# A change to a kernel

A Trainium2 kernel in raw Bass. Each change is traced through the code before it is run; then its result is given, and at the end why.

## The inputs

From the reference program:

~~~python
D_MODEL = 1024
BATCH = 1
SEQ = 256
DEPTH = 1
CHUNK = 64
GMLP_BLOCK = 128
GMLP_GROUPS = 4
GMLP_WIDTH = D_MODEL
GMLP_GROUP_DIM = GMLP_WIDTH // GMLP_GROUPS
SB_HEADS = 16
SB_HEAD_DIM = 64
SB_WIDTH = SB_HEADS * SB_HEAD_DIM
SB_QBLOCK = 128
D_FF = 2816
N_BRANCHES = 2
D_IN = 2 * GMLP_WIDTH + 3 * SB_WIDTH + N_BRANCHES * D_MODEL
EPS = 1e-6
DEPTH_2 = 2
N_MIXERS = 4
HEAD_DIM = 128
GLA_HEADS = 4
GLA_DK = D_MODEL // 2 // GLA_HEADS
GLA_DV = D_MODEL // GLA_HEADS
GLA_GATE_RANK = 16
GLA_GATE_NORMALIZER = 16.0
GLA_COLS = (GLA_HEADS * GLA_DK, GLA_HEADS * GLA_DK, GLA_HEADS * GLA_DV, GLA_HEADS * GLA_DV, GLA_GATE_RANK)
MOBA_HEADS = D_MODEL // HEAD_DIM
MOBA_BLOCK = 256
MOBA_TOPK = 3
MOBA_QCHUNK = 16
MOBA_COLS = (D_MODEL, D_MODEL, D_MODEL)
ROPE_THETA = 500000.0
ROPE_DIM = HEAD_DIM // 4
NEG_INF = -1e30
GDN_HEADS = D_MODEL // HEAD_DIM
GDN_DK = HEAD_DIM
GDN_WIDTH = GDN_HEADS * GDN_DK
GDN_CONV = 4
HGRN_HEADS = 8
HGRN_F_DIM = 128
def setup_inputs(seed=0):
    out = dict(first_inputs(seed))
    for name, value in second_inputs(seed + 1).items():
        if name != "x":
            out[name + "_2"] = value
    return out
def setup_inputs(seed=0):
    import zlib
    import numpy as np
    out = dict(_drawn_inputs(seed))
    spreads = {}
    factors = {'b_gate': 5.086,
     'gmlp_ln_g': 4.105,
     'gmlp_ln_b': 3.698,
     'ff2_norm': 2.933,
     'gla_b_gk_2': 8.0,
     'gla_norm_g_2': 8.0}
    for name, (base, spread) in spreads.items():
        noise = np.random.default_rng([zlib.crc32(name.encode()), seed]).standard_normal(out[name].shape)
        drawn = base * np.exp(spread * noise) if base else spread * noise
        out[name] = __import__('jax').numpy.asarray(drawn.astype(out[name].dtype))
    for name, factor in factors.items():
        out[name] = (out[name] * factor).astype(out[name].dtype)
    return out
~~~

## The kernel

This version passes the check below. Parts that the changes do not touch are left out, as marked.

~~~python
from contextlib import ExitStack
import numpy as np
import concourse.bass as bass
from concourse import mybir
F32 = mybir.dt.float32
FR = mybir.dt.float32r
I32 = mybir.dt.int32
ALU = mybir.AluOpType
ACT = mybir.ActivationFunctionType
AX = mybir.AxisListType.X
P = 128
D = 1024
FF = 2816
NR = 5
NS = 6
# ... lines 16 to 25 left out
def turn_pieces():
    rest, parts = 0.15915494309189533577, []
    for shift in (15, 28, 41, 54):
        part = np.floor(rest * 2.0 ** shift + 0.5) / 2.0 ** shift
# ... lines 30 to 36 left out
def build(nc, x, ff1_norm, ff1_w_gate, ff1_w_up, ff1_w_down, mix_norm, w_in, b_gate, gmlp_ln_g, gmlp_ln_b,
# ... lines 38 to 41 left out
    with ctx:
        sems = {}
        def S(name):
            if name not in sems:
                sems[name] = ctx.enter_context(nc.semaphore("s_" + name))
            return sems[name]
# ... lines 48 to 51 left out
        wh = sb("wh", [P, NS, 1024], FR)
        wl = sb("wl", [P, NS, 1024], FR)
        X = sb("X", [P, 2, D])
        XTH = sb("XTH", [P, 8, 256], FR)
        XTL = sb("XTL", [P, 8, 256], FR)
        gbc = sb("gbc", [P, D])
        bbc = sb("bbc", [P, D])
        SC = sb("SC", [P, 4, 512])
        ident = sb("ident", [P, P])
# ... lines 61 to 68 left out
        ps = ctx.enter_context(nc.psum_tensor("ps", [P, 8, 512], F32))
# ... lines 70 to 78 left out
        gcol = st[:, 72:80]
# ... lines 80 to 190 left out
        def wh_of(j):
            return wh[:, place[j], :] if place[j] < NS else wh2[:, place[j] - NS, :]
        def wl_of(j):
            return wl[:, place[j], :] if place[j] < NS else wl2[:, place[j] - NS, :]
# ... lines 195 to 209 left out
        def bank_of(name, t):
            return 2 * (blocks[name][0] % 2) + t
# ... lines 212 to 247 left out
        for half in range(2):
# ... lines 249 to 257 left out
        for half in range(2):
# ... lines 259 to 263 left out
        for key in (("la", 0), ("la", 1), "dec"):
# ... lines 265 to 271 left out
        for half in range(2):
# ... lines 273 to 286 left out
        plan_aux_h("f4")
        def aux_bank(key):
            return aux_table[key][0]
        def filled(key):
            return S("filled"), aux_table[key][1]
        def emptied(key):
            sem, count = aux_table[key][3]
            return S(sem), count
        def high(key):
            return S(f"hi{aux_table[key][0]}"), aux_table[key][4]
        def aux4(key):
            return ps[:, aux_bank(key), :].rearrange("p (k n) -> p k n", k=4)
        def rows(t):
            return slice(t * P, (t + 1) * P)
        def cols(half):
            return slice(512 * half, 512 * half + 512)
        def hsl(half):
            return slice(4 * half, 4 * half + 4)
        SCALED = (1, 2, 3)
        def load_chunk(e, j):
            src, n, width, k0 = chunks[j]
            if j >= NR:
                e.wait_ge(S("wl"), j - NR + 1)
            e.dma_start(raw[:, j % NR, 0:n * width].rearrange("p (k n) -> p k n", k=n), src).then_inc(
                S(f"raw{j % NR}"), 16)
        def sp_program(e):
            def load_half(j, h):
# ... lines 314 to 322 stand in the diff
            e.dma_start(X[:, 1, :], x[0, P:2 * P, :]).then_inc(S("x1"), 16)
            for j in range(HALVES, len(chunks)):
                load_chunk(e, j)
            for t in range(2):
                for h in range(2):
                    e.wait_ge(S(f"xg{t}{h}"), 7)
                    e.dma_start(out[0, rows(t), cols(h)], X[:, t, cols(h)]).then_inc(S("stored"), 16)
            e.wait_ge(S("stored"), 64)
        pe_seen = {"fills": 0}
        def pe_last_fill(key, ins):
            pe_seen["fills"] += 1
            assert aux_table[key][1] == pe_seen["fills"], key
            ins.then_inc(S("filled"), 1)
        def pe_wait_free(e, key):
            for sem, count in filter(None, aux_table[key][2]):
                e.wait_ge(S(sem), count)
        def pe_turn(e, key, srcs):
            pe_wait_free(e, key)
            for i, src in enumerate(srcs):
                ins = e.transpose(ps[:, aux_bank(key), i * P:(i + 1) * P], src, ident[:, :])
            pe_last_fill(key, ins)
        def pe_turn_x(e, stage, t, half):
            key = ("x", stage, t, half)
            if stage == 1:
                e.wait_ge(S("x1" if t else f"x0{half}"), 16)
            else:
                e.wait_ge(S(f"xg{t}{half}"), stage - 1)
            if stage in SCALED[1:]:
                pe_turn(e, key, [SC[:, 2 * t + half, rows(i)] for i in range(4)])
            else:
                pe_turn(e, key, [X[:, t, half * 512 + i * P:half * 512 + (i + 1) * P] for i in range(4)])
        def wait_parts(key_of):
            def wait(e, part, t, kt):
                if kt % 4 == 0:
                    if part == "h":
                        e.wait_ge(*high(key_of(t, kt // 4)))
                    else:
                        e.wait_ge(*emptied(key_of(t, kt // 4)))
            return wait
        def wait_x(stage):
# ... lines 363 to 376 stand in the diff
            o = ps[:, bank_of(name, t), 0:width]
            if k0 == 0 and ev_count[name, t] > 1:
                e.wait_ge(S(f"ev{bank_of(name, t)}"), ev_count[name, t] - 1)
            for c in range(n):
                kt, w = k0 + c, slice(c * width, (c + 1) * width)
                if t == 0 and j < HALVES:
                    e.wait_ge(S("wh" if c else "wh_first"), j + 1)
                elif t == 0 and c == 0:
                    e.wait_ge(S("wh"), j + 1)
                if wait:
                    wait(e, "h", t, kt)
                e.matmul(o, lh[:, kt, rows(t)], high[:, w], start=kt == 0, stop=False)
                if t == 0 and j < HALVES:
                    e.wait_ge(S("wl" if c else "wl_first"), j + 1)
                elif t == 0 and c == 0:
                    e.wait_ge(S("wl"), j + 1)
                e.matmul(o, lh[:, kt, rows(t)], low[:, w], start=False, stop=False)
            for c in range(n):
                kt, w = k0 + c, slice(c * width, (c + 1) * width)
                if wait:
                    wait(e, "l", t, kt)
                ins = e.matmul(o, ll[:, kt, rows(t)], high[:, w], start=False, stop=kt == kts - 1)
            if t == 1:
                ins.then_inc(S("used"), 1)
            elif j == end - 1:
                ins.then_inc(S("mm0"), 1)
        def pe_gemm(e, name, lh, ll, wait=None, tail=0):
            b, at, end, width, kts = blocks[name]
            tail = min(tail, end - at)
            for j in range(at, end - tail):
                for t in range(2):
                    yield t, j - at
                    pe_products(e, name, t, j, lh, ll, wait)
                yield None
            if tail:
                for t in range(2):
                    for j in range(end - tail, end):
                        yield t, j - at
                        pe_products(e, name, t, j, lh, ll, wait)
                yield None
        def pe_plain(e, name, lh, ll, wait=None, tail=0, side=()):
            for now in pe_gemm(e, name, lh, ll, wait, tail):
                if now is None:
# ... lines 420 to 425 stand in the diff
        def pe_last(e, name, lh, ll, stage, wait=None, tail=4):
            b, at, end, width, kts = blocks[name]
            for now in pe_gemm(e, name, lh, ll, wait, tail):
                if now == (1, end - at - 1) and stage in FIRST:
                    for t, h in FIRST[stage]:
                        pe_turn_x(e, stage, t, h)
                yield now
        def pe_ffn(e, f, stage, halves):
            HH, HL, SG, HB = ffn_tiles[f]
            def turn_h(cb, n):
                for t in range(2):
                    e.wait_ge(*ev(f"{f}u{512 * cb}", t))
                    pe_turn(e, ("h", f, cb, t), [HB[:, (2 * cb + t) % 4, rows(k)] for k in range(n // P)])
            wait_h = wait_parts(lambda t, cb: ("h", f, cb, t))
            before = None
            for cb, (c0, n) in enumerate(CBS):
                if cb == 0:
                    pe_first(e, f"{f}g0", stage, halves)
                else:
                    for i, now in enumerate(pe_gemm(e, f"{f}g{c0}", XTH, XTL)):
                        if now == (0, 1):
                            turn_h(*before)
                pe_plain(e, f"{f}u{c0}", XTH, XTL)
                before = (cb, n)
            for now in pe_gemm(e, f"{f}d0", HH, HL, wait_h):
                if now == (0, 1):
                    turn_h(*before)
            for now in pe_last(e, f"{f}d1", HH, HL, stage + 1, None, 5):
                if now == (0, 1) and f == "f1":
                    for t, h in EARLY:
                        pe_turn_x(e, 2, t, h)
        def pe_mixer(e):
            done = set()
            e.wait_ge(S("const"), CONSTS)
            def run(name, lh=XTH, ll=XTL, wait=None, tail=0, side=()):
                pe_plain(e, name, lh, ll, wait, tail, side)
# ... lines 462 to 466 left out
            def mix(half):
                for t in range(2):
                    key = ("mix", t, half)
                    pe_wait_free(e, key)
                    e.wait_ge(*emptied("ws"))
# ... lines 472 to 477 left out
            def turn_ya(half):
                for t in range(2):
                    e.wait_ge(*emptied(("mix", t, half)))
# ... lines 481 to 492 left out
            def attention():
# ... lines 494 to 516 left out
                def scores(k):
                    key, m = ("z", k), k % 2
                    pe_wait_free(e, key)
                    e.wait_ge(*emptied(("qk", k)))
# ... lines 521 to 568 left out
            def wait_yb(e, part, t, kt):
                if t == 0:
                    e.wait_ge(S("yh" if part == "h" else "yl"), kt + 1)
# ... lines 572 to 576 left out
            for now in pe_gemm(e, "wb0", YBH, YBL, wait_yb):
# ... lines 578 to 587 left out
            for now in pe_gemm(e, "wo0", YAH, YAL, wait_parts(lambda t, half: ("m", t, half)), 4):
# ... lines 589 to 594 left out
        def pe_gla(e):
# ... lines 596 to 600 left out
            e.wait_ge(S(f"ev{bank_of('low', 0)}"), ev_count["low", 0] - 1)
            e.wait_ge(S("wl"), at + 1)
# ... lines 603 to 613 left out
            def gates():
                yield
                for t in range(2):
                    key = ("la", t)
                    pe_wait_free(e, key)
# ... lines 619 to 625 left out
                pe_wait_free(e, "dec")
# ... lines 627 to 636 left out
                for t in range(2):
                    for tag, sums in (("cum", cumL), ("suf", sufL)):
                        pe_wait_free(e, (tag, t))
# ... lines 640 to 647 left out
                def head_scores(h):
                    key = ("st", h)
                    pe_wait_free(e, key)
                    if h == 0:
                        for t in range(2):
                            e.wait_ge(*emptied(("qdt", t)))
                            e.wait_ge(*emptied(("kit", t)))
# ... lines 655 to 666 left out
                    pe_wait_free(e, key)
# ... lines 668 to 674 left out
                def head_out(h):
# ... lines 676 to 679 left out
                    e.wait_ge(*emptied(("kv", h)))
# ... lines 681 to 707 left out
            for now in pe_gemm(e, "go0", GTH, GTL, wait_parts(lambda t, half: ("o", t, half)), 2):
# ... lines 709 to 712 left out
        def pe_moba(e):
            done, pt, ot = set(), set(), set()
            def heads():
# ... lines 716 to 721 left out
                for i in range(8 + 1):
                    if i < 8:
                        m, key = i % 2, ("mz", i)
                        pe_wait_free(e, key)
                        e.wait_ge(*emptied(("mqk", i)))
# ... lines 727 to 743 left out
            def values():
                for h0 in range(0, 8, 2):
# ... lines 746 to 753 left out
                    for h in range(h0, h0 + 2):
                        e.wait_ge(*emptied(("mpt", h)))
# ... lines 756 to 762 left out
            def wait_ot(e, part, t, kt):
                if kt % 2 == 0 and t == 0:
                    e.wait_ge(S("vh" if part == "h" else "vl"), kt // 2 + 1)
            side = []
            pe_first(e, "mq0", 6, LAST[6])
            pe_plain(e, "mk0", XTH, XTL)
            done.add("mk0")
            side.append(heads())
            for name in ("mq1", "mk1", "mv0", "mv1"):
                pe_plain(e, name, XTH, XTL, side=side)
# ... lines 773 to 775 left out
            for now in pe_gemm(e, "mo0", OTH, OTL, wait_ot):
                if now is None:
                    advance(side)
                else:
                    while not {2 * now[1], 2 * now[1] + 1} <= ot:
                        advance(side)
            for now in pe_last(e, "mo1", OTH, OTL, 7):
                if now is None:
                    advance(side)
# ... lines 785 to 799 stand in the diff
            pe_gla(e)
            pe_ffn(e, "f3", 5, LAST[5])
            pe_moba(e)
            pe_ffn(e, "f4", 7, LAST[7])
        def act_program(e):
            at_chunk = {"next": 0, "step": 0, "own": 0, "rows": 0, "squares": None}
            def own(ins):
# ... lines 807 to 809 left out
            def high_to(last):
                while at_chunk["next"] <= min(last, len(chunks) - 1):
# ... lines 812 to 816 left out
                    e.activation(wh_of(j)[:, 0:m], raw[:, j % NR, 0:m], ACT.Copy).then_inc(S("wh"), 1)
# ... lines 818 to 841 left out
                    yield None
            def no_readout(name, tail=0, side=()):
                for t in block(name, tail):
                    if t is None:
                        advance(side)
            def split(key, dst, src):
                e.wait_ge(*filled(key))
                e.activation(dst, src, ACT.Copy).then_inc(high(key)[0], 1)
            def high_x(key, k):
                return e.activation(XTH[:, k, rows(key[2])], aux4(key)[:, k % 4, :], ACT.Copy, scale=gcol[:, k:k + 1])
            def split_x(stage, t, half):
                key = ("x", stage, t, half)
                if stage == 1:
                    e.wait_ge(*filled(key))
                    for k in range(4 * half, 4 * half + 4):
                        turned = high_x(key, k)
                    turned.then_inc(high(key)[0], 1)
                    return
                split(key, XTH[:, hsl(half), rows(t)], aux4(key))
            def squares(t, half, *updated):
# ... lines 862 to 864 left out
                at_chunk["rows"] += half
                ins = e.activation(SQ, X[:, t, cols(half)], ACT.Square, accum_out=ss[:, 2 * t + half:2 * t + half + 1])
                if half == 0:
                    at_chunk["squares"] = (S("act"), own(ins))
                else:
                    ins.then_inc(S("sq"), 1)
                    at_chunk["squares"] = (S("sq"), at_chunk["rows"])
# ... lines 872 to 876 left out
            def ffn(f, stage, halves, rs_stage, side):
                HH, HL, SG, HB = ffn_tiles[f]
                left = list(halves)
                def split_h(cb, n):
                    for t in range(2):
                        key = ("h", f, cb, t)
                        m = n // P
                        split(key, HH[:, 4 * cb:4 * cb + m, rows(t)], aux4(key)[:, 0:m, :])
                before = None
                for cb, (c0, n) in enumerate(CBS):
                    name = f"{f}g{c0}"
                    steps = 0
                    for t in block(name, 4 if cb == 0 else 0):
                        if t is None:
                            if cb > 0 and steps == 0:
                                split_h(*before)
                            steps += 1
                            advance(side)
                            continue
                        if cb == 0 and t == 0:
                            while left:
                                split_x(stage, *left.pop(0))
                            if f == "f1":
                                for r in range(2):
                                    for h in range(2):
                                        squares(r, h, S("x1" if r else f"x0{h}"), 16)
                        e.wait_ge(*product(name, t))
                        if cb > 0:
                            e.wait_ge(*ev(f"{f}u{CBS[cb - 1][0]}", t))
                        if rs_stage:
                            e.wait_ge(S(f"rs{t}"), rs_stage)
                        e.activation(SG[:, t, 0:n], ps[:, bank_of(name, t), 0:n], ACT.Silu,
                                     scale=rs[:, t:t + 1] if rs_stage else 1.0).then_inc(ev(name, t)[0], 1)
# ... lines 910 to 933 left out
            def rotary():
                ang, a2, a1, a0, al, acc, pr, rd = [a[:, :, :] for a in rot]
                e.wait_ge(S("turns"), 1)
                e.activation(a1, pr, ACT.Sin, scale=6.2831854820251465).then_inc(S("sin"), 1)
                e.wait_ge(S("turns"), 2)
                e.activation(a0, a2, ACT.Sin, scale=6.2831854820251465).then_inc(S("cos"), 1)
            def rotary_steps():
                for _ in range(11):
                    yield
                rotary()
            def mixer():
                done = set()
                def plain(name, dst, half, side):
                    for t in block(name):
                        if t is None:
                            advance(side)
                        elif t == 0:
                            e.wait_ge(*product(name, t))
                            e.activation(dst[:, t, cols(half)], ps[:, bank_of(name, t), :], ACT.Copy,
                                         scale=rs[:, t:t + 1]).then_inc(ev(name, t)[0], 1)
                    done.add(name)
                def gelu(name, dst, half, t):
                    e.wait_ge(*product(name, t))
                    e.activation(dst[:, t, cols(half)], ps[:, bank_of(name, t), :], ACT.Gelu,
                                 scale=rs[:, t:t + 1]).then_inc(ev(name, t)[0], 1)
# ... lines 959 to 974 left out
                for t in block("u0"):
                    if t is not None:
                        if t == 0:
                            e.wait_ge(*emptied("ws"))
# ... lines 979 to 988 left out
                for t in block("q0"):
# ... lines 990 to 993 left out
                    elif t == 0:
                        e.wait_ge(*product("q0", 0))
                        e.activation(Q[:, 0, cols(0)], ps[:, bank_of("q0", 0), :], ACT.Copy,
                                     scale=rs[:, 0:1]).then_inc(ev("q0", 0)[0], 1)
# ... lines 998 to 1000 left out
                def attention():
                    def copy_pair(k):
# ... lines 1003 to 1005 left out
                        e.activation(QK[:, k % 2, :], ps[:, aux_bank(("qk", k)), :], ACT.Copy).then_inc(
# ... lines 1007 to 1009 left out
                    for k in range(8 + 1):
# ... lines 1011 to 1027 left out
                        if k < 8:
                            if k > 0:
                                e.wait_ge(S("spl"), k)
                            e.wait_ge(*emptied(("z", k)))
# ... lines 1032 to 1043 left out
                        if k < 8:
# ... lines 1045 to 1047 left out
                            e.activation(SPH[:, :], SP_, ACT.Copy).then_inc(S("sph"), 1)
                        more()
                        yield
                        if k > 0:
                            e.wait_ge(S("y"), k)
                            e.activation(YBH[:, k - 1, :], ps[:, 7, 0:256], ACT.Copy).then_inc(S("yh"), 1)
# ... lines 1054 to 1092 left out
            def gla():
                done = set()
                def copy_first(name, dst, at):
                    e.wait_ge(*product(name, 0))
                    e.activation(dst[:, 0, at], ps[:, bank_of(name, 0), :], ACT.Copy).then_inc(ev(name, 0)[0], 1)
# ... lines 1098 to 1108 left out
                def gates():
                    yield
                    for t in range(2):
                        e.wait_ge(*emptied(("la", t)))
# ... lines 1113 to 1120 left out
                    e.activation(DEC[:, :, :, :].rearrange("p t h c -> p (t h c)"), ps[:, aux_bank("dec"), 0:16],
                                 ACT.Exp).then_inc(emptied("dec")[0], 1)
# ... lines 1123 to 1125 left out
                    for t in range(2):
# ... lines 1127 to 1133 left out
                        e.activation(E1[:, 1, :], ps[:, b, :], ACT.Exp, scale=-1.0).then_inc(
                            emptied(("cum", t))[0], 1)
                        e.wait_ge(*filled(("suf", t)))
                        e.activation(KE[:, t, :], ps[:, b2, :], ACT.Exp).then_inc(emptied(("suf", t))[0], 1)
                        yield
                        for tag, dst in (("qdt", QDT), ("kit", KIT)):
                            e.wait_ge(*filled((tag, t)))
                            e.activation(dst[:, :, rows(t)], aux4((tag, t)), ACT.Copy).then_inc(
                                emptied((tag, t))[0], 1)
                        yield
                    def head_scores(h):
# ... lines 1145 to 1148 left out
                        e.activation(SS[:, m, 0, :], ps[:, aux_bank(("kv", h)), 0:256], ACT.Copy).then_inc(
# ... lines 1150 to 1181 left out
                for half in range(2):
                    name = f"gg{half}"
                    for t in block(name):
                        if t is None:
                            advance(side)
                        else:
                            e.wait_ge(*product(name, t))
                            e.activation(GG[:, t, cols(half)], ps[:, bank_of(name, t), :], ACT.Silu).then_inc(
# ... lines 1190 to 1200 left out
            def moba():
                done, pt, ot = set(), set(), set()
                parts = (slice(0, P), slice(P, 384))
                def copy_first(name, dst, half):
                    e.wait_ge(*product(name, 0))
                    e.activation(dst[:, 0, cols(half)], ps[:, bank_of(name, 0), :], ACT.Copy).then_inc(
                        ev(name, 0)[0], 1)
                def heads():
                    def copy_head(i):
# ... lines 1210 to 1212 left out
                        e.activation(QKT[:, i % 2, :], ps[:, aux_bank(("mqk", i)), :], ACT.Copy).then_inc(
# ... lines 1214 to 1216 left out
                    for i in range(8 + 1):
# ... lines 1218 to 1223 left out
                        if i > 0:
                            key = ("mpt", i - 1)
                            e.wait_ge(*filled(key))
                            e.activation(PT[:, i - 1, :], ps[:, aux_bank(key), 0:384], ACT.Copy).then_inc(
# ... lines 1228 to 1238 left out
                def values():
                    for h0 in range(0, 8, 2):
# ... lines 1241 to 1243 left out
                        e.activation(OTH[:, h0:h0 + 2, :].rearrange("p a n -> p (a n)"), ps[:, 6 + h0 // 2 % 2, :],
                                     ACT.Copy).then_inc(S("vh"), 1)
# ... lines 1246 to 1258 left out
                for name, dst, half in (("mq1", MQ, 1), ("mk1", MK, 1), ("mv0", MV, 0), ("mv1", MV, 1)):
                    for t in block(name):
                        if t is None:
                            advance(side)
                        elif t == 0:
# ... lines 1264 to 1268 left out
                for j in range(at, end):
                    high_to(lead(j - 2, 2 if j > at + 1 else 0))
                    at_chunk["step"] = j
                    for _ in range(2):
# ... lines 1273 to 1275 left out
                for t in block("mo1", 4):
                    if t is None:
                        advance(side)
                    elif t == 1:
                        first_x(7)
                while side:
                    advance(side)
            e.dma_start(SC[0:8, 0, 0:P], ff1_norm[0].rearrange("(k p) -> k p", p=P)).then_inc(S("grow"), 16)
            tables("silu_and_others")
            e.wait_ge(S("gturn"), 1)
            e.activation(gcol, ps[:, 7, 0:8], ACT.Copy).then_inc(S("gcol"), 1)
            e.wait_ge(S("gcol"), 1)
            def high_half(j, h):
                e.wait_ge(S(f"raw{j}" if h else f"raw{j}first"), 16)
                e.activation(wh_of(j)[:, cols(h)], raw[:, j, cols(h)], ACT.Copy).then_inc(S("wh" if h else "wh_first"), 1)
            key = ("x", 1, 0, 0)
            e.wait_ge(*filled(key))
            for k in range(2):
                high_x(key, k).then_inc(S("x_high"), 1)
                high_half(0, k)
            high_x(key, 2)
            high_x(key, 3).then_inc(high(key)[0], 1)
# ... lines 1298 to 1314 left out
        def dve_program(e):
# ... lines 1316 to 1321 left out
            def low_to(last):
                while at_chunk["next"] <= min(last, len(chunks) - 1):
                    j = at_chunk["next"]
                    m = chunks[j][1] * chunks[j][2]
                    e.wait_ge(S("wh"), j + 1)
                    e.tensor_tensor(wl_of(j)[:, 0:m], raw[:, j % NR, 0:m], wh_of(j)[:, 0:m].bitcast(F32),
                                    ALU.subtract).then_inc(S("wl"), 1)
# ... lines 1329 to 1354 left out
                for t in block(name, tail):
                    if t is None:
                        advance(side)
            def product_of(name, t):
                e.wait_ge(*product(name, t))
                return ps[:, bank_of(name, t), 0:blocks[name][3]]
# ... lines 1361 to 1374 stand in the diff
            def first_x(stage):
                for r, h in FIRST.get(stage, ()):
                    low_x(stage, r, h)
            def scaled_x(t, half):
                e.tensor_tensor(SC[:, 2 * t + half, :], X[:, t, cols(half)], gbc[:, cols(half)], ALU.mult).then_inc(
                    S(f"xg{t}{half}"), 1)
# ... lines 1381 to 1384 left out
            def full_rms(t):
                e.wait_ge(S("sq"), 6 + t + 1)
                own(e.tensor_scalar(rs[:, t:t + 1], ss[:, 2 * t:2 * t + 1], ss[:, 2 * t + 1:2 * t + 2], 1.0 / D,
                                    ALU.add, ALU.mult))
# ... lines 1389 to 1392 left out
                for half in range(2):
                    e.scalar_tensor_tensor(X[:, t, cols(half)], X[:, t, cols(half)], rs[:, t:t + 1], gbc[:, cols(half)],
                                           ALU.mult, ALU.mult).then_inc(S(f"xg{t}{half}"), 1)
            def layer_norm(name, t, half, stage):
                e.wait_ge(*ev(name, t))
                own(e.bn_stats(bn[:, t, half, :], X[:, t, cols(half)]))
# ... lines 1399 to 1405 left out
                for h in range(2):
                    own(e.scalar_tensor_tensor(X[:, t, cols(h)], X[:, t, cols(h)], mv[:, t, 0:1], gbc[:, cols(h)],
                                               ALU.subtract, ALU.mult))
# ... lines 1409 to 1411 left out
                for h in range(2):
                    e.scalar_tensor_tensor(X[:, t, cols(h)], X[:, t, cols(h)], rs[:, t:t + 1], bbc[:, cols(h)],
                                           ALU.mult, ALU.add).then_inc(S(f"xg{t}{h}"), 1)
            def residual(name, t, half, stage):
                o = product_of(name, t)
                e.scalar_tensor_tensor(X[:, t, cols(half)], X[:, t, cols(half)], ALPHA, o, ALU.mult, ALU.add).then_inc(
                    ev(name, t)[0], 1)
                layer_norm(name, t, half, stage)
            def ffn(f, stage, halves, side):
# ... lines 1421 to 1428 left out
                for cb, (c0, n) in enumerate(CBS):
# ... lines 1430 to 1439 left out
                    for t in block(name):
# ... lines 1441 to 1445 left out
                        if stage in SCALED:
                            ins = e.scalar_tensor_tensor(dst, o, rs[:, t:t + 1], SG[:, t, 0:n], ALU.mult, ALU.mult)
                        else:
                            ins = e.tensor_tensor(dst, o, SG[:, t, 0:n], ALU.mult)
                        ins.then_inc(ev(name, t)[0], 1)
                    before = (cb, n)
                def down(half, t):
# ... lines 1453 to 1457 left out
                    if f == "f1" and half == 0:
                        for sem in (("x00", "x01") if t == 0 else ("x1",)):
                            e.wait_ge(S(sem), 16)
                    e.scalar_tensor_tensor(X[:, t, cols(half)], o, 0.5, X[:, t, cols(half)], ALU.mult, ALU.add).then_inc(
# ... lines 1462 to 1486 left out
            def rotary():
# ... lines 1488 to 1522 left out
                e.tensor_tensor(pr, acc, rd, ALU.subtract).then_inc(S("turns"), 1)
# ... lines 1524 to 1528 left out
                e.tensor_tensor(a2, acc, rd, ALU.subtract).then_inc(S("turns"), 1)
# ... lines 1530 to 1535 left out
            def mixer():
                done = set()
                def second(name, dst, half):
                    o = product_of(name, 1)
                    e.tensor_scalar(dst[:, 1, cols(half)], o, rs[:, 1:2], None, ALU.mult).then_inc(ev(name, 1)[0], 1)
# ... lines 1541 to 1547 left out
                def group_norms(half, t):
# ... lines 1549 to 1564 left out
                    for i, c in groups:
                        ins = e.scalar_tensor_tensor(VG[:, t, c], VG[:, t, c], LNB[:, i, 0:1], bbc[:, c],
# ... lines 1567 to 1581 left out
                def mixed(half):
                    for t in range(2):
# ... lines 1584 to 1588 left out
                        for g in range(2):
                            gg = 2 * half + g
                            c = slice(256 * gg, 256 * gg + 256)
                            ins = e.scalar_tensor_tensor(U[:, t, c], ps[:, aux_bank(key), 256 * g:256 * g + 256],
# ... lines 1593 to 1731 left out
            def gla():
# ... lines 1733 to 1749 left out
                def gates():
# ... lines 1751 to 1767 left out
                    for t in range(2):
# ... lines 1769 to 1772 left out
                        e.wait_ge(*emptied(("suf", t)))
                        e.wait_ge(*ev("gk", t))
                        e.tensor_tensor(KE[:, t, :], KG[:, t, :], KE[:, t, :], ALU.mult).then_inc(S("ke"), 1)
                        e.wait_ge(S("ke"), t + 1)
                        e.tensor_tensor(KG[:, t, :], KG[:, t, :], E1[:, 1, :], ALU.mult).then_inc(S("ki"), 1)
                        yield
                        yield
                    def head_scores(h):
# ... lines 1781 to 1785 left out
                        e.tensor_scalar(STm[:, m, :, :].rearrange("p a b -> p (a b)"), ps[:, aux_bank(key), 0:P],
                                        BIG, -BIG, ALU.min, ALU.max).then_inc(emptied(key)[0], 1)
                        e.wait_ge(*emptied(key))
                        for t in range(2):
                            for r in (0, 64):
                                ins = e.tensor_tensor(STm[r:r + 64, m, t, :], STm[r:r + 64, m, t, :],
# ... lines 1792 to 1796 left out
                        e.wait_ge(*emptied("dec"))
                        e.scalar_tensor_tensor(SS[:, m, 1, :], SS[:, m, 0, :], DEC[:, 0, h, 1:2], ps[:, 6, 0:256],
                                               ALU.mult, ALU.add).then_inc(S("kv6"), 1)
                        e.wait_ge(S("kv6"), h + 1)
                        e.scalar_tensor_tensor(SS[:, m, 2, :], SS[:, m, 1, :], DEC[:, 1, h, 0:1],
                                               ps[:, aux_bank(key), 256:512], ALU.mult, ALU.add).then_inc(
                            emptied(key)[0], 1)
                    def head_out(h):
# ... lines 1805 to 1808 left out
                        for t in range(2):
                            i = 2 * h + t
                            e.scalar_tensor_tensor(O[:, t, vs], ps[:, 7, 256 * t:256 * t + 256], OS[:, i, 1:2],
                                                   gbc[:, vs], ALU.mult, ALU.mult).then_inc(S("og"), 1)
                    def half_out(half):
                        e.wait_ge(S("og"), 4 * half + 4)
                        for t in range(2):
                            e.wait_ge(*ev(f"gg{half}", t))
                            e.tensor_tensor(O[:, t, cols(half)], O[:, t, cols(half)], GG[:, t, cols(half)],
                                            ALU.mult).then_inc(S("oo"), 1)
# ... lines 1819 to 1855 left out
            def moba():
# ... lines 1857 to 1859 left out
                def copy_second(name, dst, half):
                    o = product_of(name, 1)
                    e.tensor_copy(dst[:, 1, cols(half)], o).then_inc(ev(name, 1)[0], 1)
                def rope(name, dst, half, count):
# ... lines 1864 to 1876 left out
                    for t in range(2):
                        e.tensor_tensor(x1[:, t], r0[:, t], r1[:, t], ALU.subtract)
                        ins = e.tensor_tensor(x2[:, t], r2[:, t], r3[:, t], ALU.add)
                    ins.then_inc(S("rope"), 1)
                def heads():
                    scale = 128.0 ** -0.5
                    yield
                    for i in range(8 + 1):
                        m = i % 2
                        if i < 8:
# ... lines 1887 to 1890 left out
                            e.scalar_tensor_tensor(PR[:, m, :], ps[:, aux_bank(key), 0:384], scale, neg2[:, :],
                                                   ALU.mult, ALU.add).then_inc(emptied(key)[0], 1)
                            e.wait_ge(*emptied(key))
# ... lines 1894 to 1896 left out
                            e.tensor_scalar(mx[:, i, 2:4], mx[:, i, 0:2], -1.0, None, ALU.mult).then_inc(S("mx"), 1)
# ... lines 1898 to 1914 left out
                def values():
                    for h0 in range(0, 8, 2):
# ... lines 1917 to 1920 left out
                        e.tensor_tensor(OTL[:, h0:h0 + 2, :].rearrange("p a n -> p (a n)"), ps[:, 6 + h0 // 2 % 2, :],
                                        top.bitcast(F32), ALU.subtract).then_inc(S("vl"), 1)
# ... lines 1923 to 1925 left out
                for t in block("mq0", 4):
                    if t == 0:
                        for r, h in LAST[6]:
                            low_x(6, r, h)
                    elif t == 1:
# ... lines 1931 to 1938 left out
                for name, dst, half, count in (("mq1", MQ, 1, 2), ("mk1", MK, 1, 3), ("mv0", MV, 0, None),
                                               ("mv1", MV, 1, None)):
                    for t in block(name):
                        if t is None:
                            advance(side)
                        elif t == 1:
# ... lines 1945 to 1967 left out
                while side:
                    advance(side)
            def low_half(j, h):
                top = wh_of(j)[:, cols(h)]
                e.wait_ge(S("wh" if h else "wh_first"), j + 1)
                e.tensor_tensor(wl_of(j)[:, cols(h)], raw[:, j, cols(h)], top.bitcast(F32), ALU.subtract).then_inc(
# ... lines 1974 to 1980 stand in the diff
            for j in range(2, HALVES):
                for h in range(2):
                    low_half(j, h)
            at_chunk["next"] = HALVES
            ffn("f1", 1, [(1, 0), (1, 1)], [rotary()])
            mixer()
# ... lines 1987 to 1991 left out
        def pool_program(e):
# ... lines 1993 to 2010 left out
            def recip_sqrt(dst, src, scale, eps, n):
                own(e.tensor_scalar(dst, src, scale, eps, ALU.mult, ALU.add))
# ... lines 2013 to 2128 left out
~~~

## The check

Each version is built for the chip and then run in the instruction-level simulator with its race detector on. The run must end, and the outputs must be finite and agree with the reference within bounds. A version can fail by a data race, a semaphore race, a deadlock, NaN or inf, wrong values, a read of memory that it has not written, or a refusal by the build. The simulator fills memory that was never written with NaN and refuses most reads of bytes that still belong to an earlier tile.

## Change 1, to the kernel above

~~~diff
--- before.py
+++ after.py
@@ -314,9 +314,9 @@
                 src = chunks[j][0]
                 e.dma_start(raw[:, j, cols(h)], src[:, h, :]).then_inc(S(f"raw{j}" if h else f"raw{j}first"), 16)
             e.dma_start(X[:, 0, cols(0)], x[0, 0:P, cols(0)]).then_inc(S("x00"), 16)
-            load_half(0, 0)
+            for h in range(2):
+                load_half(0, h)
             e.dma_start(X[:, 0, cols(1)], x[0, 0:P, cols(1)]).then_inc(S("x01"), 16)
-            load_half(0, 1)
             for j in range(1, HALVES):
                 for h in range(2):
                     load_half(j, h)
@@ -363,14 +363,30 @@
             whole = wait_parts(lambda t, half: ("x", stage, t, half))
             def wait_first(e, part, t, kt):
                 if t == 0 and kt < 2:
-                    if part == "h":
-                        e.wait_ge(S("x_high"), kt + 1)
-                    elif kt == 0:
-                        whole(e, "l", t, 0)
+                    e.wait_ge(S("x_high" if part == "h" else "x_low"), kt + 1)
                 else:
-                    whole(e, part, t, 0 if part == "h" and t == 0 and kt == 2 else kt)
+                    whole(e, part, t, 0 if t == 0 and kt == 2 else kt)
             return wait_first if stage == 1 else whole
+        def idle(e, n):
+            for _ in range(n):
+                e.matmul(ps[:, 6, 0:P], ident[:, :], ident[:, :], start=True, stop=True)
+        def pe_first_products(e, name, wait):
+            o = ps[:, bank_of(name, 0), :]
+            for kt in range(2):
+                w = cols(kt)
+                e.wait_ge(S("wh" if kt else "wh_first"), 1)
+                wait(e, "h", 0, kt)
+                e.matmul(o, XTH[:, kt, rows(0)], wh_of(0)[:, w], start=kt == 0, stop=False)
+                if kt == 0:
+                    idle(e, 1)
+                e.wait_ge(S("wl" if kt else "wl_first"), 1)
+                e.matmul(o, XTH[:, kt, rows(0)], wl_of(0)[:, w], start=False, stop=False)
+                wait(e, "l", 0, kt)
+                e.matmul(o, XTL[:, kt, rows(0)], wh_of(0)[:, w], start=False, stop=False)
         def pe_products(e, name, t, j, lh, ll, wait):
+            if t == 0 and j == 0:
+                pe_first_products(e, name, wait)
+                return
             b, at, end, width, kts = blocks[name]
             _, n, _, k0 = chunks[j]
             high, low = wh_of(j), wl_of(j)
@@ -420,6 +436,8 @@
                     advance(side)
         def pe_first(e, name, stage, halves):
             for now in pe_gemm(e, name, XTH, XTL, wait_x(stage), 4):
+                if now == (0, 1) and stage == 1:
+                    pe_turn_x(e, 1, 0, 1)
                 if now == (0, 3):
                     for t, h in halves:
                         pe_turn_x(e, stage, t, h)
@@ -785,15 +803,12 @@
             while side:
                 advance(side)
         def pe_program(e):
-            def idle(n):
-                for _ in range(n):
-                    e.matmul(ps[:, 6, 0:P], ident[:, :], ident[:, :], start=True, stop=True)
             e.wait_ge(S("const"), 2)
-            idle(3)
+            idle(e, 3)
             e.wait_ge(S("grow"), 16)
             e.transpose(ps[:, 7, 0:8], SC[0:8, 0, 0:P], ident[0:8, 0:8]).then_inc(S("gturn"), 1)
-            for h in range(2):
-                pe_turn_x(e, 1, 0, h)
+            pe_turn_x(e, 1, 0, 0)
+            idle(e, 4)
             pe_ffn(e, "f1", 1, [(1, 0), (1, 1)])
             pe_mixer(e)
             pe_ffn(e, "f2", 3, LAST[3])
@@ -1361,14 +1376,16 @@
             def low(key, dst, src, top):
                 e.wait_ge(*high(key))
                 e.tensor_tensor(dst, src, top.bitcast(F32), ALU.subtract).then_inc(emptied(key)[0], 1)
+            def low_piece(key, k):
+                t = key[2]
+                return e.scalar_tensor_tensor(XTL[:, k, rows(t)], aux4(key)[:, k % 4, :], gcol[:, k:k + 1],
+                                              XTH[:, k, rows(t)].bitcast(F32), ALU.mult, ALU.subtract)
             def low_x(stage, t, half):
                 key = ("x", stage, t, half)
                 if stage == 1:
                     e.wait_ge(*high(key))
-                    for i in range(4):
-                        k = 4 * half + i
-                        ins = e.scalar_tensor_tensor(XTL[:, k, rows(t)], aux4(key)[:, i, :], gcol[:, k:k + 1],
-                                                     XTH[:, k, rows(t)].bitcast(F32), ALU.mult, ALU.subtract)
+                    for k in range(4 * half, 4 * half + 4):
+                        ins = low_piece(key, k)
                     ins.then_inc(emptied(key)[0], 1)
                     return
                 low(key, XTL[:, hsl(half), rows(t)], aux4(key), XTH[:, hsl(half), rows(t)])
@@ -1974,7 +1991,11 @@
                     S("wl" if h else "wl_first"), 1)
             for h in range(2):
                 low_half(0, h)
-            low_x(1, 0, 0)
+                e.wait_ge(S("x_high"), h + 1)
+                low_piece(("x", 1, 0, 0), h).then_inc(S("x_low"), 1)
+            e.wait_ge(*high(("x", 1, 0, 0)))
+            low_piece(("x", 1, 0, 0), 2)
+            low_piece(("x", 1, 0, 0), 3).then_inc(emptied(("x", 1, 0, 0))[0], 1)
             for h in range(2):
                 low_half(1, h)
             low_x(1, 0, 1)
~~~

### Trace

1. Hunks in order.
 - SP: `load_half(0, 1)` is issued before the `x01` load. Semaphores `raw0first`, `raw0`, `x01`.
 - `wait_first`: low parts kt 0 and 1 wait on a new `x_low`; kt 2 waits on the whole half for both parts.
 - `idle(e, n)` is hoisted (bank 6). New `pe_first_products` works on bank `bank_of(name, 0)`, with `wh_first`, `wh`, `wl_first`, `wl`, `x_high`, `x_low`. `pe_products` diverts to it for t == 0, j == 0.
 - `pe_first`: turns ("x",1,0,1) at `now == (0, 1)`.
 - `pe_program`: only ("x",1,0,0) is turned up front, then `idle(e, 4)`.
 - DVE: `low_piece` is factored out; the opening sequence interleaves pieces 0 and 1 with `low_half(0, h)`, then runs pieces 2 and 3.

2. SP. `load_half(0, h)` writes raw[:, 0, cols(h)]; X[:, 0, cols(1)] is disjoint. Each semaphore still receives one 16. ACT waits `raw{j}first` or `raw{j}`, and PE waits `x01` ≥ 16 in `pe_turn_x`. No wait relied on the old position. Closed.

3. PE walk order. `pe_first` passes tail 4. Chunks at stage 1 have n = 2 and width 512, so kts = 8 gives chunks 0..3, and `min(4, 4)` puts all of them in the tail. The order is t = 0: j = 0, 1, 2, 3; then t = 1: j = 0..3. The yield (0, 0) comes first, then `pe_first_products`; (0, 1) turns ("x",1,0,1), then chunk 1 runs; (0, 3) turns the t = 1 halves.

4. Does `pe_first_products` compute the same sum? For kt = 0: XTH·wh with start, XTH·wl, XTL·wh. For kt = 1 the same without start. That is six products, as in the generic code with n = 2. Stop is set by chunk 3 at kt = 7. The generic function increments `used` only for t == 1 and `mm0` only at j == end-1 = 3, so leaving both out is right. The skipped `ev` wait needs `ev_count > 1`; f1g0 at global chunk 0 is the first block of its bank. j == 0 is a global chunk index, so no other block diverts. t = 1, j = 0 takes the generic path.

5. Can the idle matmul inside the chain clear anything? It writes ps bank 6 with start, while the open group is in bank 0. The Trainium skill's PSUM page says that a first_mm clears bits only over its own 2 KiB bank and the written quadrants. The group in bank 0 or 1 keeps its bits.

6. Does an idle into bank 6 hit a live tile? `idle(e, 4)` now follows the transpose of ("x",1,0,0). If that key's `aux_bank` were 6, the data would be destroyed or race with ACT. The planner lines (212 to 286) are left out. What is visible: products use banks 0..3, so aux keys start at 4 or above, and bank 6 and 7 are also addressed directly. The first key planned is most naturally bank 4. This cannot be closed from print. By (0, 3), when a t = 1 half may use bank 6, all idles are earlier on the same PE queue, and matmuls complete in program order.

7. Fill count. `pe_last_fill` asserts `aux_table[key][1] == fills`. Order is (0,0), (0,1), then (1,0), (1,1). That is the same order as before, so the assertion holds.

8. Deadlock? PE before (0, 1) needs x_high 1 and 2, wh_first 1, wh 1, wl_first 1, wl 1, x_low 1 and 2.
 - ACT, after filled of (0,0): high_x 0 (x_high 1), high_half(0,0) (wh_first 1), high_x 1 (x_high 2), high_half(0,1) (wh 1), high_x 2, high_x 3. None needs the second turn.
 - DVE: low_half(0,0) waits wh_first 1, x_high 1, piece 0 (x_low 1); low_half(0,1) waits wh 1, x_high 2, piece 1 (x_low 2); then high(key), pieces 2 and 3, emptied.
 - ACT's hidden lines may then wait for filled of (0,1); PE reaches it without chunk 1. `x01` needs only SP. No cycle.

9. Waits of later chunks. Chunk 1, kt = 2: "h" calls whole with kt 0, waiting high of (0,0); "l" does the same with emptied, which piece 3 raises after piece 2 on strict-FIFO DVE. kt = 3 is behind it. kt = 4 waits on half 1. For t = 1 the condition `t == 0 and kt == 2` is false, so kt 0 waits its own half. Covered.

10. Piece operands. `low_piece` reads one PSUM tensor input, a [P,1] gcol scalar and XTH bitcast, writing XTL in SBUF. It is the same instruction as before. gcol is written by ACT, which waits `gcol` ≥ 1 before `high_x`; x_high therefore carries that order. XTH k = 0 and 1 are covered by x_high 1 and 2. XTL k is published by x_low k+1.

11. Semaphores. x_low has one incrementer (DVE), and the emptied count still rises once for this key, so later counts are unchanged.

12. PSUM bank sharing. Previously DVE waited for `high(key)`, after all ACT reads of the bank. Now piece 0 waits only for x_high 1, so high_x 1, 2 and 3 on ACT are unordered with it, in the same bank and quadrants. The skill's PSUM page says that even reads against reads collide on hardware. Both are reads, so no value depends on their order. Timing: when wh_first rises, ACT goes to high_x 1, 128 elements, about 0.4 µs. DVE first does low_half(0,0), 512 fp32 elements in 1× mode, about 0.7 µs, before piece 0. After wh rises ACT does high_x 2 and 3 while DVE does low_half(0,1). Piece 0 can meet ACT only if its half lags. An actual overlap is unlikely but not excluded; whether the detector flags unordered reads is not printed.

13. Weighing. Data flow, counts and progress close. The riskiest new access is piece 0 reading the x bank beside ACT's `high_x`; its data are closed by `e.wait_ge(S("x_high"), h + 1)`, while the bank sharing is open only as read against read. Second is the unseen aux bank against bank 6. The forecast is a pass, with a bank conflict as the main alternative.

Verdict before the run: it passes the check (chance of passing: 66 in 100).

### Result

The version failed with a data race.

~~~text
PsumBankConflict: PSUM bank conflict (core 0): DVE READ(ps) and the earlier Activation READ(ps) both use PSUM bank 4, partitions 0-31, and nothing orders them: the earlier instruction is Activation instruction #8 and engine DVE is only synchronized with Activation instructions through #4.
Prior Instruction I-8299 : ACT Activation out=[dt.float32r@XTH_set+768:[[2048, 128], [1, 128]]] in=[dt.float32@ps_set+2432:[[4096, 128], [1, 128]], 0, dt.float32@st_set+75:[[96, 128], [1, 1]], 0] func=ActivationFunctionType.Copy  update:S[s_hi4]++1
Current Instruction I-10268 : DVE TensorScalarPtr wait:S[s_x_high]>=1 out=[dt.float32r@XTL_set:[[2048, 128], [1, 128]]] in=[dt.float32@ps_set+2048:[[4096, 128], [1, 128]], dt.float32@st_set+72:[[96, 128], [1, 1]], dt.float32@XTH_set:[[2048, 128], [1, 128]]] op0=AluOpType.mult reverse0=False op1=AluOpType.subtract reverse1=False apply_transpose=False is_tensor_scalar_addr=False is_scalar_tensor_tensor=True is_tensor_tensor_scan=False negate_second_output=False  update:S[s_x_low]++1
~~~

## Trying a fix

Step 12 found it: the DVE read is piece 0 at `ps_set+2048`, waiting `s_x_high>=1`; the Activation read is `high_x(key, 3)` at `ps_set+2432`, instruction #8, raising `s_hi4`. DVE is synchronized only through #4. Bank 4 needs every ACT read ordered before piece 0.

~~~diff
--- before.py
+++ after.py
@@ -1992,7 +1992,6 @@
             for h in range(2):
                 low_half(0, h)
-                e.wait_ge(S("x_high"), h + 1)
+                e.wait_ge(*high(("x", 1, 0, 0)))
                 low_piece(("x", 1, 0, 0), h).then_inc(S("x_low"), 1)
-            e.wait_ge(*high(("x", 1, 0, 0)))
             low_piece(("x", 1, 0, 0), 2)
             low_piece(("x", 1, 0, 0), 3).then_inc(emptied(("x", 1, 0, 0))[0], 1)
~~~

Piece 0 now starts after `high_x(key, 3)`, the last ACT read of bank 4, and the later pieces follow on the DVE queue. ACT's four `high_x` and two `high_half` calls wait for nothing from DVE, so no cycle appears. The `x_low`, `x_high` and `emptied` counts stay. Bank 4 for this key also keeps the bank 6 idles apart from it. The left-out ACT lines and planner are the remaining risk, a modest one. Chance of passing: 88 in 100.

The patched version passed the check.

The run confirms that `e.wait_ge(*high(("x", 1, 0, 0)))` cures the conflict; nothing was run on a chip. "Bank 4 needs every ACT read ordered before piece 0" overstates it: either direction of order per pair, or separate banks, would do. Given up is the overlap of pieces 0 and 1 with ACT's later reads. `low_half(0, 1)`, which reads no PSUM, now waits too; it could go before the wait.

## Why change 1 failed

The rule comes from the message and the Trainium skill's PSUM page: ScalarE and VectorE reads of one bank and quadrant that overlap in time raise `PSUM_COLLISION` and mostly return wrong data, disjoint columns included. Before the change, `low_x(1, 0, 0)` waited for `high(key)`, which stands after all four ACT reads. On hardware the fault appears when two reads overlap; how often they would was not run.

The trace in hindsight. Step 12 found the pair and dismissed it: "Both are reads, so no value depends on their order." The page it had just cited says that colliding readers mostly get wrong data. Step 12 also left open whether the detector flags unordered reads; the message shows that it does.

It then used timing as a defence. By the pages' figures, counted from `wh_first`, ACT finishes `high_x` 1 and `high_half(0, 1)` near 1.0 µs, and piece 0 runs from about 0.7 to 0.98 µs, so the margin before `high_x` 2 is nearly nil. Piece 1 was given no figures: it starts near 1.7 µs, about when `high_x` 3 ends. Timing closes neither; a wait or separate banks would.

Step 6's guess of bank 4 is confirmed by the message, so the idles into bank 6 did not hit this key. Step 13 repeated step 12's error: it ranked the right access first, but closed only its data and discounted the bank sharing as "read against read".

To carry over. When a whole-tile wait is split into per-piece waits on a PSUM tile, check that each of the other engine's remaining accesses to that bank and quadrant is ordered before or after the consumer's access. Two unordered reads from different engines conflict there even at disjoint columns.
